# A change to a kernel

A Trainium2 kernel in Tile. Each change is traced through the code before it is run; then its result is given, and at the end why.

## The inputs

From the reference program:

~~~python
D_MODEL = 1024
BATCH = 1
SEQ = 256
DEPTH = 2
N_MIXERS = 2
N_NSA_LAYERS = (DEPTH + N_MIXERS - 1) // N_MIXERS
N_SSD_LAYERS = DEPTH // N_MIXERS
NSA_HEADS = 16
NSA_HEAD_DIM = 64
NSA_KV_GROUPS = 4
NSA_HEADS_PER_GROUP = NSA_HEADS // NSA_KV_GROUPS
COMP_BLOCK = 32
COMP_STRIDE = 16
COMP_HIDDEN = 256
SEL_BLOCK = 64
N_SELECT = 16
N_LOCAL_BLOCKS = 2
WINDOW = 512
N_BRANCHES = 3
WIN_Q_BLOCK = 128
SEL_Q_BLOCK = 16
NSA_Q_DIM = NSA_HEADS * NSA_HEAD_DIM
NSA_KV_DIM = NSA_KV_GROUPS * NSA_HEAD_DIM
NSA_PROJ_DIM = NSA_Q_DIM + 2 * N_BRANCHES * NSA_KV_DIM + NSA_HEADS * N_BRANCHES
SSD_EXPAND = 2
SSD_D_INNER = SSD_EXPAND * D_MODEL
SSD_HEAD_DIM = 64
SSD_HEADS = SSD_D_INNER // SSD_HEAD_DIM
SSD_GROUPS = 4
SSD_STATE = 128
SSD_CONV = 4
SSD_CHUNK = 128
SSD_CONV_DIM = SSD_D_INNER + 2 * SSD_GROUPS * SSD_STATE
SSD_PROJ_DIM = SSD_D_INNER + SSD_CONV_DIM + SSD_HEADS
FFN_HIDDEN = 2816
FFN_CONV = 3
RMS_EPS = 1e-6
NEG_INF = -1e30
SEL_FORCE = 1e9
DEPTH_2 = 1
CHUNK = 64
def setup_inputs(seed=0):
    out = dict(first_inputs(seed))
    for name, value in second_inputs(seed + 1).items():
        if name != "x":
            out[name + "_2"] = value
    return out
def setup_inputs(seed=0):
    import zlib
    import numpy as np
    out = dict(_drawn_inputs(seed))
    spreads = {}
    factors = {'ssd_conv_b': 2.93,
     'ssd_d': 3.053,
     'mem_norm_2': 35.19,
     'norm_pre_mix_2': 3.568,
     'norm_post_mix_2': 6.568,
     'norm_pre_ffn_2': 14.532,
     'norm_post_ffn_2': 91.483,
     'gdn_out_norm_2': 75.183}
    for name, (base, spread) in spreads.items():
        noise = np.random.default_rng([zlib.crc32(name.encode()), seed]).standard_normal(out[name].shape)
        drawn = base * np.exp(spread * noise) if base else spread * noise
        out[name] = __import__('jax').numpy.asarray(drawn.astype(out[name].dtype))
    for name, factor in factors.items():
        out[name] = (out[name] * factor).astype(out[name].dtype)
    return out
~~~

## The kernel

This version passes the check below. Parts that the changes do not touch are left out, as marked.

~~~python
from collections import deque
from contextlib import ExitStack, contextmanager
import numpy as np
import concourse.bass as bass
import concourse.bacc as bacc
import concourse.tile as tile
from concourse import mybir
F32 = mybir.dt.float32
F32R = mybir.dt.float32r
BF16 = mybir.dt.bfloat16
AF = mybir.ActivationFunctionType
ALU = mybir.AluOpType
AX = mybir.AxisListType
PSUM = bass.MemoryType.PSUM
P = 128
S = 256
D = 1024
KT = D // P
FFN = 2816
NPAIR = FFN // P
EPS = 1e-6
SLAB = 2048
# ... lines 23 to 29 stand in the diff
HOLD = 4
TAIL_IN = 1
NEXT = (("gain02", "ffn_up0"), ("gain10", "ssd_up"), ("gain12", "ffn_up1"), ("norm_pre_mix_2", "gdn_up"), ("norm_pre_ffn_2", "ffn_up2"))
NSA_OUT = 2
NF = (1.8, 4.3, 1.0, 1.7, 0.0, 25.4, 27.1, 36.4, 3.6, 0.6, 0.0, 1.7, 0.6, 0.0, 5.9, 0.0, 17.5, 0.6, 1.4, 1.6, 2.0, 0.0, 0.3, 0.9, 22.3, 0.7, 3.9, 10.1, 17.8, 8.3, 2.0, 7.7, 15.3)
ATT = 1
BF = (1.7, 1.8, 0.0, 1.5, 1.5, 9.5, 1.5, 1.3, 0.0, 1.5, 2.5, 9.5, 1.5, 2.5, 0.0, 1.5, 1.5, 0.0)
GF = (5.0, 5.3, 2.2, 0.0, 1.3, 0.0, 3.8, 0.0, 0.0, 5.2, 5.7, 2.6, 1.3, 0.0, 0.6, 0.0, 0.0, 0.8, 0.0, 2.5, 0.0, 0.0, 5.3, 0.9, 2.0, 0.3, 0.0, 9.0, 15.1, 28.2, 3.0, 6.1, 0.0, 0.0, 1.3, 0.2, 2.3, 0.9, 1.8, 0.0, 0.5, 0.9, 0.0, 1.3, 0.7, 1.3, 0.0, 0.0, 0.0, 4.0, 2.1, 1.2, 1.3, 0.0, 1.0, 0.0, 0.3, 1.2, 0.0, 0.0, 2.1, 9.5, 0.0, 19.3)
W_POOL = ()
W_AHEAD = 62
TAP = 9
TAPG = 0
LEAD_N = 108
LEAD_S = 53
LEAD_G = 99
W_FIRST = 88
SD = 3.4
# ... lines 47 to 52 left out
POOL_PG = 1
# ... lines 54 to 58 left out
def _consts():
    cols, at = [], 0
    def put(name, a):
# ... lines 62 to 67 left out
        cols.append(full)
# ... lines 69 to 72 left out
    same = (i[:, None] // 64 == i[None, :] // 64).astype(np.float32)
# ... lines 74 to 79 left out
    put("half", np.stack([i < 64, i >= 64], 1))
    put("neg16", -np.stack([i % 32 < 16, i % 32 >= 16], 1).astype(np.float32))
    put("pos16", np.stack([i % 32 < 16, i % 32 >= 16], 1))
# ... lines 83 to 102 left out
    cols, at = [], 0
# ... lines 104 to 203 left out
class Net:
# ... lines 205 to 209 left out
        self.wp = pool("wp", W_BUFS)
        self.xp = pool("xp", 1)
        self.np_ = pool("np", 2)
        self.pa = pool("pa", 4, space=PSUM)
        self.pb = pool("pb", 2, space=PSUM)
# ... lines 215 to 217 left out
        self.nlo = 0
        self.hold = ()
        self.rest = False
        self.pool_lo = 0
        self.lead = 0
        self.before_pool = None
# ... lines 224 to 226 left out
    def tail(self, what, n):
        full = [self.cp.tile([P, KT * 48], dt, tag=f"tail{i}", name=self.nm("tail")) for i, dt in enumerate((F32, F32R, F32R))]
        raw, hi, lo = [v[:, :KT * n].rearrange("p (k n) -> p k n", k=KT) for v in full]
        self.nc.sync.dma_start(full[0][:, :KT * n], self.ap[what])
        return raw, hi, lo, full[0]
    def nm(self, s):
        self.n += 1
        return f"{s}_{self.n}"
# ... lines 235 to 237 left out
        return self.pb.tile([P, 512], F32, tag=kind, name=self.nm(kind))
    def c(self, name, parts=P):
        o, n = CONST_COLS[name]
        return self.cst[:parts, o:o + n]
# ... lines 242 to 258 left out
    def add(self, label, gen):
        self.q.append((label, gen))
# ... lines 261 to 264 left out
    def pace(self):
        self.fill(self.paces.popleft())
# ... lines 267 to 275 left out
    def ahead(self, lead):
        before, self.lead = self.lead, lead
        with self.tc.high_priority(offset=lead):
# ... lines 279 to 283 left out
    def need(self, label):
        while label not in self.done:
            self._step()
        self.done.discard(label)
# ... lines 288 to 293 left out
    def raw(self, name, s, c):
        raw = self.wp.tile([P, 1024], F32, tag="raw", name=self.nm("raw"), bufs=RAW_BUFS)
        if name is not None:
            self.nc.sync.dma_start(raw, self.ap[name][s][:, 1024 * c:1024 * c + 1024])
        return raw
    def slab(self, name, s):
        return [self.halves(self.raw(name, s, c)) for c in range(2)]
    def first_slabs(self, name, tail, src):
        nc = self.nc
        raws = [[self.raw(None, s, c) for c in range(2)] for s in range(2)]
        ws = [[self.pair() for _ in range(2)] for _ in range(2)]
        nc.sync.dma_start(self.par0, self.ap["params"][:, :self.par0.shape[1]])
        for k in range(0, KT, 2):
            sl = slice(k * S, k * S + 2 * S)
# ... lines 308 to 310 left out
            if k == 0 and tail is not None:
                tail = self.tail(*tail)
        def prepare(k):
            sl = slice(k % 4 * S, k % 4 * S + 2 * S)
            for s in range(2):
                self.split(raws[s][k // 4][:, sl], *(w[:, sl] for w in ws[s][k // 4]))
            if k == 0 and tail is not None:
                self.split(*tail[:3])
# ... lines 319 to 331 stand in the diff
    def wk(self, w, k, cs):
        return [t.rearrange("p (k c) -> p k c", k=4)[:, k % 4, cs] for t in w[k // 4]]
    def mm3(self, ps, whi, wlo, xhi, xlo, start, stop):
        self.mm(ps, whi, xhi, start, False)
        self.mm(ps, whi, xlo, False, False)
        self.mm(ps, wlo, xhi, False, stop)
    def up(self, name, s, x, evac, tok=False):
        w = self.slab(name, s)
        ps = self.bank("u")
        for c in range(2):
            cs = slice(c * P, c * P + P)
            out = ps[:, c * S:c * S + S]
            for k in range(KT):
                if tok:
                    self.mm3(out, x.hi[k][:, cs], x.lo[k][:, cs], *self.wk(w, k, slice(0, S)), k == 0, k == KT - 1)
# ... lines 347 to 351 left out
    def down(self, w, accs, y, first, last, tts=(0, 1)):
        for tt in tts:
            ts = slice(tt * P, tt * P + P)
            for half in range(2):
                cs = slice(512 * half, 512 * half + 512)
                self.mm3(accs[2 * tt + half], y[0][:, ts], y[1][:, ts], w[0][:, cs], w[1][:, cs], first, last)
                yield 2 * tt + half
    def stat(self, ps, sq, first, last, ones=None):
        for tt in range(2):
            self.mm(ps[:, tt:tt + 1], sq[:, tt * P:tt * P + P], self.ones_d if ones is None else ones,
                    first and tt == 0, last and tt == 1)
    def rpow(self, ps, gain=1.0, eps=EPS, pool=None):
        nc = self.nc
        pool = pool or self.np_
        ms = pool.tile([P, 2], F32, tag="ms", name=self.nm("ms"))
        self.mean = nc.vector.tensor_scalar(ms, ps[:, :2], eps, None, op0=ALU.add)
        r = pool.tile([P, 2], F32, tag="rs", name=self.nm("rs"), bufs=3)
        self.before_pool = nc.gpsimd.tensor_tensor(r, ms, self.mhalf.to_broadcast([P, 2]), op=ALU.pow)
        if gain != 1.0:
            nc.vector.tensor_scalar(r, r, gain, None, op0=ALU.mult)
        return r
    def warm(self, n):
        ps = self.bank("u") if n else None
        for _ in range(n):
            self.mm(ps[:, :P], self.ones, self.ones)
    def rbank(self, r):
        pr = self.bank()
        for tt in range(2):
            self.mm(pr[:, tt * P:tt * P + P], r[:, tt:tt + 1].to_broadcast([P, P]), self.c("ident"))
        return pr
    @contextmanager
    def after(self, *instructions):
        with ExitStack() as st:
            for ins in instructions:
                st.enter_context(self.tc.issue_after(ins.ins))
            yield st
    @contextmanager
    def urgent(self):
# ... lines 390 to 397 stand in the diff
        more = self.stage < len(STAGES) - 1
        left = X()
        left.r = self.np_.tile([P, 2], F32, tag="xr", name=self.nm("xr"))
        ss, sh, ms, r = [self.np_.tile([P, n], F32, tag=f"post{i}", name=self.nm("post")) for i, n in enumerate((4, 2, 4, 2))]
        covered = len(self.q) > 0
        plain = more and not covered
        left.ws = [[], []]
        left.x = X()
        if more:
# ... lines 407 to 414 stand in the diff
            for k in range(4):
                self.tr(turned[half, tt][:, k * P:k * P + P], source[tt][half][:, k * P:k * P + P])
        def feature(k, tt):
            if tt == 0:
                for v, e in ((left.x.hi, "hi"), (left.x.lo, "lo")):
                    v.append(self.xp.tile([P, S], F32R, tag=f"x{e}{k}", name=self.nm(f"x{e}")))
            ts = slice(tt * P, tt * P + P)
            h, l = left.x.hi[k][:, ts], left.x.lo[k][:, ts]
            ps = turned[k // 4, tt][:, k % 4 * P:k % 4 * P + P]
            act = nc.scalar.activation(h, ps, AF.Copy, scale=self.pc(gain, k))
            return act, nc.vector.scalar_tensor_tensor(l, ps, self.pc(gain, k), h.bitcast(F32), op0=ALU.mult, op1=ALU.subtract)
        def stat(tt):
            one = slice(tt, tt + 1)
            junk = self.np_.tile([P, D], BF16, tag="psq", name=self.nm("psq"), bufs=2)
            nc.scalar.activation(junk, self.h[tt], AF.Square, scale=1 / 32, accum_out=sh[:, one])
            nc.vector.tensor_scalar(ms[:, 2 + tt:3 + tt], sh[:, one], EPS, None, op0=ALU.add)
            self.before_pool = nc.gpsimd.tensor_tensor(left.r[:, one], ms[:, 2 + tt:3 + tt], self.mhalf, op=ALU.pow)
        left.turn, left.feature, left.stat, left.covered = turn, feature, stat, covered
        source = [[self.h[tt][:, 512 * half:512 * half + 512] for half in range(2)] for tt in range(2)]
        if plain:
            for c, i in ((0, 0), (0, 1), (1, 0)):
                quarter(c, i)
        for tt in range(2):
            for n, (w, y) in enumerate(items):
                last = n == len(items) - 1
                for half in self.down(w, accs, y, False, last, (tt,)):
                    if last:
                        with self.urgent():
                            junk = self.np_.tile([P, 512], F32, tag="psq", name=self.nm("psq"), bufs=2)
                            if half == 3 and plain:
                                for k in range(4):
                                    feature(k, 0)
                            self.squared = nc.scalar.activation(junk, accs[half], AF.Square, scale=1 / 32, accum_out=ss[:, half:half + 1])
                    if last and half == 2 and plain:
                        turn(0, 0)
            if tt and plain:
                turn(1, 0)
            one = slice(tt, tt + 1)
            with self.urgent():
                t1 = []
# ... lines 455 to 460 stand in the diff
                    for k in range(4, KT):
                        feature(k, 0)
                for half in range(2):
                    h = self.h[tt][:, 512 * half:512 * half + 512]
# ... lines 465 to 472 stand in the diff
                    stat(tt)
                for tt in range(2):
                    for half in range(2):
                        hn = self.np_.tile([P, 512], F32, tag="t1", name=self.nm("hn"), bufs=4)
                        nc.vector.tensor_scalar(hn, source[tt][half], left.r[:, tt:tt + 1], None, op0=ALU.mult)
                        source[tt][half] = hn
            self.fill(BF[3 * self.stage + 2])
            turn(0, 0)
            self.drain()
            turn(1, 0)
            for c in range(2):
                for i in range(2):
                    quarter(c, i)
# ... lines 486 to 488 left out
    def enter(self, left, src, gain, name, evacs, tail=None, then=None):
        nc = self.nc
        x = X() if left is None else left.x
        self.nlo = 0
        if left is None:
            ws, prepare, tail = self.first_slabs(name, tail, src)
            self.start_rest()
            self.warm(WARM[2])
        else:
            ws = left.ws
            if not left.covered:
                x.r = left.r
            if tail is not None:
# ... lines 502 to 504 left out
        if left is None:
            st = self.bank()
        sqs = []
        def first(k):
            h = self.xp.tile([P, S], F32R, tag=f"xhi{k}", name=self.nm("xhi"))
            x.hi.append(h)
            return nc.scalar.activation(h, src[k // 2][:, k % 2], AF.Copy, scale=self.pc(gain, k))
        def second(k):
            l = self.xp.tile([P, S], F32R, tag=f"xlo{k}", name=self.nm("xlo"))
# ... lines 514 to 528 left out
        def by_token(k, tt):
# ... lines 530 to 532 left out
            whs = [self.wk(w, k, slice(0, S)) for w in ws]
# ... lines 534 to 541 left out
        def away(tt):
            for i, ps in enumerate(pss):
                if tt == 0:
                    rows.append(self.np_.tile([P, 512], F32, tag="t1", name=self.nm("rows"), bufs=4))
                nc.scalar.activation(rows[i][:, tt * S:tt * S + S], ps[:, tt * S:tt * S + S], AF.Copy,
                                     scale=1.0 if x.r is None else x.r[:, tt:tt + 1])
        def tails():
# ... lines 549 to 553 left out
            flat = tail[3][:n, :S]
            nc.scalar.activation(flat, ps[:n, :S], AF.Copy)
            yield
            x.tail = ps[:, S:]
            for tt in range(2):
                self.tr(x.tail[:, 64 * tt:64 * tt + n], flat[:, tt * P:tt * P + P])
        rest = tails()
        with self.urgent():
            for k in range(KT if left is None else 0):
# ... lines 563 to 566 left out
                products(k)
                if TAIL_IN and tail is not None:
                    next(rest)
        with self.urgent():
            for tt in range(0 if left is None else 2):
                for k in range(KT):
# ... lines 573 to 580 stand in the diff
                        away(0)
                if not left.covered:
                    left.stat(tt)
                if tt:
                    away(1)
        if tail is not None:
            self.add("tail", rest)
        if then is not None:
            then(x)
        self.fill(BF[3 * self.stage])
        if left is None:
# ... lines 592 to 596 left out
            for i, e in enumerate(evacs):
                ps = self.bank("acc")
                for c in range(2):
                    for tt in range(2):
                        self.tr(ps[:, c * S + tt * P:c * S + tt * P + P], rows[i][:, tt * S + c * P:tt * S + c * P + P])
                e(ps, turned)
# ... lines 603 to 609 stand in the diff
        if left is None:
            for e, ps in zip(evacs, pss):
                e(ps, x)
        if tail is not None:
            self.need("tail")
        return x
    def scaled(self, pool, ps, rb, tag="p", bufs=2):
        if rb is None:
            return ps.rearrange("p (c s) -> p c s", c=2)
        p = pool.tile([P, 2, S], F32, tag=tag, name=self.nm(tag), bufs=bufs)
        with self.tc.high_priority(offset=URGENT // 2):
            self.nc.vector.tensor_tensor(p, ps.rearrange("p (c s) -> p c s", c=2), rb[:, None, :].to_broadcast([P, 2, S]), op=ALU.mult)
        return p
    def conv(self, u, p, w, i, taps, bias=None, pool=None):
        nc = self.nc
        col = lambda t: self.pc(w, i * taps + t)
        if bias is None:
            nc.scalar.activation(u, p, AF.Copy, scale=col(taps - 1))
        else:
            nc.scalar.activation(u, p, AF.Identity, scale=col(taps - 1), bias=self.pc(bias, i))
        if pool is not None:
            nc.scalar.activation(pool, p, AF.Copy, scale=col(taps - 2))
        for sh in range(1 if pool is None else 2, taps):
            nc.vector.scalar_tensor_tensor(u[:, sh:], p[:, :S - sh], col(taps - 1 - sh), u[:, sh:], op0=ALU.mult, op1=ALU.add)
        if pool is not None:
            nc.gpsimd.tensor_add(u[:, 1:], u[:, 1:], pool[:, :S - 1])
    def silu2(self, out, u, th):
        self.nc.scalar.activation(th, u, AF.Tanh, scale=0.5)
        self.nc.vector.scalar_tensor_tensor(out, th, 1.0, u, op0=ALU.add, op1=ALU.mult)
    def softplus(self, pool, x, n, shape):
        nc = self.nc
        t = lambda s: pool.tile([P, n], F32, tag=f"sp{s}", name=self.nm("sp" + s), bufs=1)
        ab, e, z, w, p, o = t("ab"), t("e"), t("z"), t("w"), t("p"), t("o")
        nc.vector.scalar_tensor_tensor(ab, x, -1.0, x, op0=ALU.mult, op1=ALU.max)
        nc.scalar.activation(e, ab, AF.Exp, scale=-1.0)
# ... lines 645 to 655 left out
    def start(self):
# ... lines 657 to 668 left out
        self.ones = mk("ones", P, 1.0)
        self.ones_d = mk("ones_d", 1, 1.0 / D)
        self.ones_g = mk("ones_g", 1, 1.0 / (4 * 512))
        self.ones_1 = mk("ones_1", 1, 1.0)
        self.ones_h = self.cp.tile([P, 1], F32, tag="ones_h", name="ones_h")
        nc.scalar.activation(self.ones_h, self.ones[:, :1], AF.Copy, scale=1.0 / P)
        self.mhalf = mk("mhalf", 1, -0.5)
# ... lines 676 to 689 left out
    def ffn(self, i, conv, left, gain_pre, mem=None):
        nc = self.nc
        with self.tc.tile_pool(name=f"ffn{i}", bufs=3) as fp:
# ... lines 693 to 737 left out
    def nsa(self, left):
# ... lines 739 to 741 left out
        with self.tc.tile_pool(name="nsa", bufs=1) as ap:
# ... lines 743 to 747 left out
            kt = [t(f"kt{gp}", [P, 2, S]) for gp in range(2)]
# ... lines 749 to 811 left out
            two, b2 = t("fp", [P, 2, S]), t("gb", [P, S])
            a, th = two[:, 0], two[:, 1]
# ... lines 814 to 884 left out
            def gather(gp, qt):
# ... lines 886 to 924 left out
                qs = slice(qt * P, qt * P + P)
# ... lines 926 to 962 left out
    def ssd(self, left):
        nc = self.nc
        mm = self.mm
        with self.tc.tile_pool(name="ssd", bufs=1) as sp:
# ... lines 967 to 985 left out
            zs = lambda g, s, x: up(12 + 2 * g + s, x, gate(f"z{g}{s}"))
# ... lines 987 to 1043 left out
            def weights(g, i):
# ... lines 1045 to 1060 left out
                (nc.gpsimd if g in W_POOL else nc.vector).tensor_tensor(w, ee, cb[g][:, None, :].to_broadcast([P, 2, 3 * P]), op=ALU.mult)
                return w
            def mix(g, i, w, xdt):
                py = self.bank()
                for c in range(2):
                    for e in range(2):
                        mm(py[64 * e:64 * e + 64, c * P:S], xdt[:, c, 2 * i + e, :], w[:, e, c * S:c * S + S - c * P],
# ... lines 1068 to 1077 left out
            def normed(g):
# ... lines 1079 to 1085 left out
                rb = t("rg", [P, S], b=2)
                nc.scalar.activation(rb, pr[:, :S], AF.Copy)
                ys[g] = []
                for i in range(4):
                    yn, yhi, ylo = t("yn", [P, S], b=2), t("yhi", [P, S], F32R, b=5), t("ylo", [P, S], F32R, b=5)
                    nc.vector.scalar_tensor_tensor(yn, out[f"x{g}{i // 2}"][:, i % 2], self.pc("snw", 4 * g + i), rb,
                                                   op0=ALU.mult, op1=ALU.mult)
                    self.split(yn, yhi, ylo)
                    ys[g].append((yhi, ylo))
            self.pool_lo = POOL_G
            for g in range(4):
                xdt = t("xdt", [P, 2, 8, 64], b=2)
                if g == 0:
                    self.add("B1", up(2, x, convsilu("B1", 18)))
                cb[g] = products(g)
# ... lines 1101 to 1108 stand in the diff
                with self.tc.high_priority(offset=W_FIRST):
                    ws = [weights(g, 0)]
                if g == 0:
                    self.need("x01")
                self.fill(SQ[g])
                for c in range(2):
# ... lines 1115 to 1117 left out
                    nc.vector.tensor_tensor(xdt[:, c], ps.rearrange("p (h d) -> p h d", h=8),
                                            dth[:, c, 8 * g:8 * g + 8, None].to_broadcast([P, 8, 64]), op=ALU.mult)
                if g:
                    if g > 1:
                        self.need(f"o{g - 2}")
                    normed(g - 1)
                    self.add(f"o{g - 1}", project(g - 1))
                for i in range(5):
                    if 0 < i < 4:
                        with self.tc.high_priority(offset=W_FIRST):
                            ws.append(weights(g, i))
                    if i:
                        mix(g, i - 1, ws[i - 1], xdt)
                        if i > 2:
                            if g or i == 4:
                                self.need(f"z{g}{i - 3}")
# ... lines 1134 to 1136 left out
                if g < 3:
                    self.need(f"x{g + 1}1")
# ... lines 1139 to 1142 left out
            self.pool_lo = 0
            self.run(project(3))
            return self.leave(items, accs)
    def mem_kv(self, mp, kv, tokens):
        nc = self.nc
        t = lambda s, shape, dt=F32, b=1: mp.tile(shape, dt, tag=s, name=self.nm(s), bufs=b)
# ... lines 1149 to 1152 left out
        def prepare():
            for k in range(KT):
# ... lines 1155 to 1163 left out
                x.hi.append(h)
                x.lo.append(l)
# ... lines 1166 to 1171 left out
            x.rb = t("mrb", [P, S])
            nc.scalar.activation(x.rb, pr[:, :S], AF.Copy)
# ... lines 1174 to 1177 left out
        def keys(s):
            def evac(ps, x):
                nc.vector.tensor_tensor(self.mk[:, 2 * s:2 * s + 2], ps.rearrange("p (c s) -> p c s", c=2),
                                        x.rb[:, None, :].to_broadcast([P, 2, S]), op=ALU.mult)
            return evac
        def values(s):
            def evac(ps, x):
                for tt in range(2):
                    nc.scalar.activation(self.mv[:, tt, s * S:s * S + S], ps[:, tt * S:tt * S + S], AF.Copy, scale=x.r[:, tt:tt + 1])
# ... lines 1187 to 1190 left out
    def gdn(self, left):
        nc = self.nc
        self.paces = deque(GF)
        mm = self.mm
        with self.tc.tile_pool(name="gdn", bufs=1) as gp:
            t = lambda s, shape, dt=F32, b=1: gp.tile(shape, dt, tag=s, name=self.nm(s), bufs=b)
            spare = lambda tag, b, shape=[P, S]: self.np_.tile(shape, F32, tag=tag, name=self.nm("g" + tag), bufs=b)
            kn, qn = t("kn", [P, 8, S]), t("qn", [P, 8, S])
            kg, rw, bv = t("kg", [P, 2, 8, P]), t("rw", [P, 2, 8, P]), {}
            def conv2(o, i):
                def evac(ps, x):
# ... lines 1202 to 1208 stand in the diff
            x = self.enter(left, None, "norm_pre_mix_2", "gdn_up", [conv2(two(kn, 0), 8), conv2(two(kn, 1), 10)], ("gdn_ab", 16),
                           then=lambda x: (setattr(self, "pool_lo", POOL_E), self.add("k2", up(2, x, conv2(two(kn, 2), 12)))))
            self.pool_lo = POOL_PG
            self.need("k2")
            qm, ymem, zs = {}, [], []
            def q_mem(s):
# ... lines 1215 to 1220 left out
            def attention():
                ps_, pts_, yy = {}, {}, [None]
                def scores(h):
# ... lines 1224 to 1231 left out
                    for tt in range(2):
                        nc.scalar.activation(p[:, tt], p3[:, tt], AF.Exp, scale=rsc[:, tt:tt + 1], bias=mx[:, tt:tt + 1],
# ... lines 1234 to 1238 left out
                def turn(h):
                    pt = self.bank()
                    for k in range(2):
                        for tt in range(2):
                            self.tr(pt[:, k * S + tt * P:k * S + tt * P + P], ps_[h][:, tt, k * P:k * P + P])
                    pts_[h] = t("u", [P, 512], b=2)
                    nc.scalar.activation(pts_[h], pt, AF.Copy)
# ... lines 1246 to 1255 left out
                for h in range(4 + 2 * ATT):
# ... lines 1257 to 1259 left out
                    if 0 <= h - ATT < 4:
                        turn(h - ATT)
# ... lines 1262 to 1266 left out
            for tt in range(2):
                o = 64 * tt
                nc.scalar.activation(eb[:, tt], x.tail[:, o + 8:o + 16], AF.Exp, scale=-1.0)
                nc.vector.tensor_tensor(xa[:, 8 * tt:8 * tt + 8], x.tail[:, o:o + 8], self.pc("gdtb", 0, 8), op=ALU.add)
            sp = self.softplus(gp, xa, 16, None)
            ea, gg = t("ea", [P, 8]), t("gg", [P, 2, 8])
            nc.scalar.activation(ea, self.pc("galog", 0, 8), AF.Exp)
            nc.vector.scalar_tensor_tensor(gg, sp.rearrange("p (t h) -> p t h", t=2), -1.0,
                                           ea[:, None, :].to_broadcast([P, 2, 8]), op0=ALU.mult, op1=ALU.mult)
            beta, bh = t("beta", [P, 2, 8]), t("bh", [P, 2, 8])
            nc.vector.tensor_scalar(beta, eb, 1.0, None, op0=ALU.add)
            nc.vector.reciprocal(beta, beta)
            nc.vector.tensor_scalar(bh, beta, 0.5, None, op0=ALU.mult)
            self.run(up(3, x, conv2(two(kn, 3), 14)))
            self.run(up(16, x, q_mem(0)))
            self.add("m1", up(17, x, q_mem(1)))
            q = [up(4 + s, x, conv2(two(qn, s), 2 * s)) for s in range(4)]
            self.add("q3", chain(*q) if LATE else between(attention(), chain(*q), 3))
            ps = self.bank()
            for tt in range(2):
                mm(ps[:, 8 * tt:8 * tt + 8], self.c("triblk"), gg[:, tt])
                mm(ps[:, 16 + 8 * tt:24 + 8 * tt], self.c("oneblk"), gg[:, tt])
                for c in range(2):
                    o = 32 + 8 * (2 * tt + c)
                    mm(ps[:, o:o + 8], self.c("half")[:, c:c + 1].to_broadcast([P, P]), gg[:, tt])
            G, egl, gl, eG, beG = t("G", [P, 2, 8]), t("egl", [P, 2, 8]), t("gl", [P, 4, 8]), t("eG", [P, 2, 8]), t("beG", [P, 2, 8])
            flat = lambda a: a.rearrange("p t h -> p (t h)")
            nc.scalar.activation(flat(G), ps[:, :16], AF.Copy)
            nc.scalar.activation(flat(eG), ps[:, :16], AF.Exp)
# ... lines 1296 to 1302 stand in the diff
            cs = lambda tt, c: slice(tt * P + 64 * c, tt * P + 64 * c + 64)
            v3 = lambda ps: ps.rearrange("p (u j) -> p u j", u=8)
            cb = lambda n, k=16: self.c(n)[:, None, :].to_broadcast([P, k, 64])
            bc = lambda a, tt, n, hs=slice(0, 8): a[:, tt, hs, None].to_broadcast([P, hs.stop - hs.start, n])
            half = lambda a, tt: a[:, 8 * tt:8 * tt + 8]
# ... lines 1308 to 1314 left out
            self.pace()
            pg = each(lambda u, tt, h, c: (gg[rs(c), tt, h:h + 1].to_broadcast([64, 64]), self.c("tri")[rs(c), rs(c)]))
            ad = t("ad", [P, 2, 16, 64])
            dG, L = ad[:, 0], ad[:, 1]
            el, et = m("el"), m("et")
            for tt in range(2):
                nc.vector.tensor_tensor(half(dG, tt), pg[tt], bc(G, tt, 64), op=ALU.subtract)
            nc.vector.scalar_tensor_tensor(el, dG, 0.0, cb("upper"), op0=ALU.max, op1=ALU.max)
# ... lines 1323 to 1332 stand in the diff
                return rh
            def to_rows(src, n):
                ps = self.bank()
                for tt in range(2):
                    self.tr(ps[:n, tt * P:tt * P + P], src(tt))
                rh = rows(ps[:n, :S], n)
                self.pace()
# ... lines 1340 to 1346 stand in the diff
                    nc.scalar.activation(sq, a(h), AF.Square)
# ... lines 1348 to 1360 stand in the diff
                    ps = self.bank()
                    for c in range(2):
# ... lines 1363 to 1371 stand in the diff
            yf, tb = (spare(tag, 1).rearrange("p (a b) -> p a b", a=16) for tag in ("psum", "sqs"))
            quads = [(slice(32 * q, 32 * q + 32), 32 * (q % 2)) for q in range(4)]
            for qs, o in quads:
                for a in range(2):
                    nc.vector.tensor_scalar(xp[qs, :, 16 * a:16 * a + 16].rearrange("p j u -> p u j"),
                                            L[qs, :, o + 16 * a:o + 16 * a + 16], self.c("neg16")[qs, a:a + 1], None, op0=ALU.mult)
            nc.vector.transpose(yt.rearrange("p a b -> p (a b)"), xp.rearrange("p a b -> p (a b)"))
            nc.vector.tensor_add(yf, yt[:, :, :16], yt[:, :, 16:])
            pr = t("xp", [P, 16, 32]).rearrange("p a b -> p (a b)")
            nc.vector.memset(tb, 0.0)
            nc.vector.memset(tb.rearrange("p a b -> p (a b)")[:, ::17], 1.0)
            for i in range(1, 16):
# ... lines 1384 to 1389 stand in the diff
                for i in range(4):
                    self.tr(ps[:, i * P:i * P + P], kn[:, 4 * hg + i, tt * P:tt * P + P])
                p3 = ps.rearrange("p (h d) -> p h d", h=4)
                nc.vector.tensor_tensor(kg[:, tt, hs], p3, bc(egl, tt, P, hs), op=ALU.mult)
                for i in range(4):
                    h = 4 * hg + i
                    nc.scalar.activation(rw[:, tt, h], p3[:, i], AF.Copy, scale=beG[:, tt, h:h + 1])
                yield
            rG = to_rows(lambda tt: eG[:, tt], 8)
            self.need("q3")
# ... lines 1400 to 1408 left out
            def v_turn(s):
                ps = self.bank()
                for tt in range(2):
                    for c in range(2):
                        o = (2 * tt + c) * P
# ... lines 1414 to 1420 stand in the diff
                self.add("kt", k_turn(s // 2, s % 2))
# ... lines 1422 to 1450 stand in the diff
            lm, w = dG, el
            def level(name):
                for tt in range(2):
                    nc.vector.tensor_tensor(half(lm, tt), half(L, tt), cb(name, 8), op=ALU.mult)
            def copy(dst, pss):
                for tt in range(2):
                    nc.scalar.activation(half(dst, tt), pss[tt], AF.Copy)
            def minus(dst, pss):
                for tt in range(2):
                    nc.vector.tensor_tensor(half(dst, tt), half(dst, tt), pss[tt], op=ALU.subtract)
            level("lev16")
            copy(w, each(own(lm, U)))
            level("lev32")
            self.pace()
            p1 = each(own(T, w))
            self.pace()
            p2 = each(own(w, T))
            minus(U, p1)
            minus(T, p2)
            self.pace()
            copy(w, each(own(lm, U)))
            self.pace()
            pu = each(own(T, w))
            ub = t("ad", [P, 16, P])
            for c in range(2):
                nc.vector.memset(ub[rs(c), :, rs(1 - c)], 0.0)
            for tt in range(2):
                for c in range(2):
                    nc.vector.tensor_tensor(half(ub, tt)[rs(c), :, rs(c)], half(U, tt)[rs(c)], pu[tt][rs(c)], op=ALU.subtract)
            self.pace()
            nw = t("kn", [P, 16, P])
            for tt in range(2):
                for hg in range(2):
                    self.pace()
                    ps = self.bank()
                    for i in range(4):
                        h = 4 * hg + i
                        mm(ps[:, i * P:i * P + P], rw[:, tt, h], ub[:, 8 * tt + h])
                    nc.scalar.activation(nw[:, 8 * tt + 4 * hg:8 * tt + 4 * hg + 4], ps.rearrange("p (h d) -> p h d", h=4),
                                         AF.Copy, scale=-1.0)
            self.gains(gp, "el")
# ... lines 1492 to 1494 left out
            self.need("b3")
            sts = t("et", [P, 2, 4, P])
            pos = {}
            def scan(hg):
                H = [4 * hg + i for i in range(4)]
# ... lines 1500 to 1503 left out
                for n in range(4):
                    tt, c = n // 2, n % 2
                    old, new = sts[:, (n + 1) % 2], sts[:, n % 2]
                    vn = t(("xp", "yt")[n % 2], [P, 4, P])
# ... lines 1508 to 1512 left out
                    self.pace()
                    od = lambda h: pos[h][:, S + 64 * n:S + 64 * n + 64]
                    if n:
                        for i, h in enumerate(H):
                            mm(od(h), old[:, i], qn[:, h, 64 * n:64 * n + 64], False, False)
                    self.pace()
# ... lines 1519 to 1527 left out
                                                               op0=ALU.mult, op1=ALU.add)
                    for i, h in enumerate(H):
                        mm(od(h), vn[rs(c), i], Pt[rs(c), 8 * tt + h], False, n == 3)
                    self.pace()
            def norm(hg):
                H = [4 * hg + i for i in range(4)]
# ... lines 1534 to 1540 stand in the diff
                    for c in range(2):
                        bcast(rh, ps[:, c * S:c * S + S], i + c)
                    rb = t("u", [P, 2, S], b=2)
                    nc.scalar.activation(rb, ps.rearrange("p (c s) -> p c s", c=2), AF.Copy)
                    for c in range(2):
                        h = H[i + c]
                        y = spare("sq", 3)
                        nc.vector.scalar_tensor_tensor(y, o[:, i + c], self.pc("gon"), rb[:, c], op0=ALU.mult, op1=ALU.mult)
                        nc.vector.tensor_mul(zs[0][:, h], zs[0][:, h], y)
            scan(0)
            self.need("z1")
# ... lines 1552 to 1556 left out
            def prepared(k):
                if k % 2 == 0:
                    wd[0] = self.slab("gdn_out", k // 2)
                hi = self.xp.tile([P, S], F32R, tag=f"xhi{k % KT}", name=self.nm("yhi"))
                lo = self.xp.tile([P, S], F32R, tag=f"xlo{k % KT}", name=self.nm("ylo"))
                self.split(ymem[k - 8] if k >= 8 else zs[0][:, k], hi, lo)
# ... lines 1563 to 1574 left out
            self.pool_lo = 0
            return self.leave([prepared(k) for k in order[-LAST:]], accs)
def build(tc, ap, out, stages):
    with ExitStack() as ctx:
        ctx.enter_context(tc.manual_schedule(engines={mybir.EngineType.PE}))
# ... lines 1580 to 1582 left out
        left = None
# ... lines 1584 to 1586 left out
        with tc.tile_pool(name="kv0", bufs=1) as kv0:
# ... lines 1588 to 1592 left out
            with tc.tile_pool(name="kv1", bufs=1) as kv1:
                if "ffn1" in stages:
                    left = net.ffn(1, True, left, "gain12", kv1)
                if "gdn" in stages:
                    net.start_rest()
                    for i, kv in enumerate((kv0, kv1)):
                        if f"ffn{i}" not in stages:
                            with tc.tile_pool(name="mem", bufs=1) as mp:
# ... lines 1601 to 1622 left out
~~~

## The check

Each version is built for the chip and then run in the instruction-level simulator with its race detector on. The run must end, and the outputs must be finite and agree with the reference within bounds. A version can fail by a data race, a semaphore race, a deadlock, NaN or inf, wrong values, a read of memory that it has not written, or a refusal by the build. The simulator fills memory that was never written with NaN and refuses most reads of bytes that still belong to an earlier tile. Tile gives a tile its slot at its first write; tiles of one tag take their slots in the order in which the code first writes them, while other ready work may be reordered; a deadlock over slots is found when the kernel is built. The race detector takes semaphore waits and drains, with what follows from them, as order. Queue order serves between TensorE's matmuls and transposes, except in the row-tile case below; on another engine it does not order a compute instruction's write after an earlier compute instruction's read, whatever the distance. It also counts as data races, when nothing orders them, two engines on one PSUM bank and 32-partition quadrant, reads included; two matmuls from different row tiles of one tiling mode into one bank and quadrant; and two Pool instructions in which different Q7 cores both read or both write the same 16 partitions, the cores being counted from each operand's start partition. A wait on an engine's compute instruction covers its earlier compute instructions. Most reads of SBUF or PSUM bytes last written under another tensor's name are refused, padding included.

## Change 1, to the kernel above

~~~diff
--- before.py
+++ after.py
@@ -23,7 +23,7 @@
 LAG = 4
 LAST = 3
 WARM = (4, 8, 16)
-RAW_BUFS = 4
+RAW_BUFS = 5
 W_BUFS = 6
 STAGES = ("nsa", "ffn0", "ssd", "ffn1", "gdn", "ffn2")
 URGENT = 2000
@@ -319,13 +319,13 @@
         return ws, prepare, tail
     def pair(self):
         return [self.wp.tile([P, 1024], F32R, tag=f"w{e}", name=self.nm(f"w{e}")) for e in ("hi", "lo")]
-    def halves(self, raw, on_pool=False):
+    def halves(self, raw):
         hi, lo = self.pair()
         self.nlo += 1
         with self.after(*self.hold) as st:
             st.enter_context(self.tc.high_priority(offset=W_AHEAD))
-            pool = on_pool or self.pool_lo and self.nlo % self.pool_lo == 0
-            if pool and not on_pool and self.before_pool is not None:
+            pool = self.pool_lo and self.nlo % self.pool_lo == 0
+            if pool and self.before_pool is not None:
                 st.enter_context(self.tc.issue_after(self.before_pool.ins))
             self.split(raw, hi, lo, self.nc.gpsimd if pool else None)
         return hi, lo
@@ -390,8 +390,8 @@
         E = mybir.EngineType
         with self.tc.manual_schedule(engines={E.Activation, E.DVE, E.Pool}), self.tc.high_priority(offset=URGENT):
             yield
-    def gains(self, pool, tag="gains"):
-        self.gain_row = pool.tile([P, D], F32, tag=tag, name=self.nm("gains"))
+    def gains(self, pool, tag="gains", bufs=1):
+        self.gain_row = pool.tile([P, D], F32, tag=tag, name=self.nm("gains"), bufs=bufs)
         self.nc.sync.dma_start(self.gain_row, self.ap["post_gains"][self.stage])
     def leave(self, items, accs):
         nc = self.nc
@@ -407,8 +407,8 @@
             gain, name = NEXT[self.stage]
             self.hold = ()
             self.pool_lo = 0
-        def quarter(c, i, pool=False):
-            left.ws[i].append(self.halves(self.raw(name, i, c), pool))
+        def quarter(c, i):
+            left.ws[i].append(self.halves(self.raw(name, i, c)))
         turned = {}
         def turn(half, tt):
             turned[half, tt] = self.bank()
@@ -455,6 +455,8 @@
                 for half in range(2):
                     t1.append(self.np_.tile([P, 512], F32, tag="t1", name=self.nm("t1"), bufs=4))
                     nc.vector.tensor_tensor(t1[half], accs[2 * tt + half], self.gain_row[:, 512 * half:512 * half + 512], op=ALU.mult)
+                if plain and tt == 0:
+                    quarter(1, 1)
                 nc.vector.scalar_tensor_tensor(ms[:, one], ss[:, 2 * tt:2 * tt + 1], EPS, ss[:, 2 * tt + 1:2 * tt + 2], op0=ALU.add, op1=ALU.add)
                 nc.gpsimd.tensor_tensor(r[:, one], ms[:, one], self.mhalf, op=ALU.pow)
                 if tt and plain:
@@ -465,8 +467,6 @@
                     self.added = nc.vector.scalar_tensor_tensor(h, t1[half], r[:, one], h, op0=ALU.mult, op1=ALU.add)
                     if not more:
                         nc.sync.dma_start(self.out[:, D * tt + 512 * half:D * tt + 512 * half + 512], h)
-                if plain and tt == 0:
-                    quarter(1, 1, True)
         if covered:
             with self.urgent():
                 for tt in range(2):
@@ -573,8 +573,8 @@
                     if tt or left.covered:
                         new = left.feature(k, tt)
                     by_token(k, tt)
-                    if tt == 0 and k in (4, 6):
-                        left.turn(k // 2 - 2, 1)
+                    if tt == 0 and k > 5:
+                        left.turn(k - 6, 1)
                     if tt == 1 and k == HOLD:
                         self.hold = new
                     if tt and k == 5:
@@ -603,7 +603,7 @@
         self.fill(BF[3 * self.stage + 1])
         if x.r is not None:
             pr = self.rbank(x.r)
-            x.rb = self.np_.tile([P, S], F32, tag="rb", name=self.nm("rb"))
+            x.rb = self.np_.tile([P, S], F32, tag="rb", name=self.nm("rb"), bufs=1)
             with self.urgent():
                 nc.scalar.activation(x.rb, pr[:, :S], AF.Copy)
         self.hold = ()
@@ -1101,8 +1101,9 @@
                 if g < 3:
                     for s in range(2):
                         self.add(f"x{g + 1}{s}", xs(g + 1, s, x))
+                if g == 3:
+                    self.gains(sp, "xdt", 2)
                 if g == 1:
-                    self.gains(sp)
                     self.add("C1", up(3, x, convsilu("C1", 22)))
                 for s in range(g == 0, 2):
                     self.add(f"z{g}{s}", zs(g, s, x))
@@ -1202,7 +1203,7 @@
                     p, u = self.scaled(gp, ps, x.rb), t("u", [P, 2, S], b=2)
                     for c in range(2):
                         self.conv(u[:, c], p[:, c], "gcw", i + c, 4, pool=spare("sq", 3) if c < TAPG else None)
-                    self.silu2(o() if callable(o) else o, u, t("th", [P, 2, S], b=2))
+                    self.silu2(o() if callable(o) else o, u, t("th", [P, 2, S]))
                 return evac
             up = lambda s, x, e: self.up("gdn_up", s, x, e)
             two = lambda a, s: a[:, 2 * s:2 * s + 2]
@@ -1296,7 +1297,6 @@
             nc.scalar.activation(flat(gl), ps[:, 32:64], AF.Exp)
             nc.vector.tensor_sub(flat(egl), ps[:, 16:32], flat(G))
             nc.scalar.activation(egl, egl, AF.Exp)
-            nc.vector.tensor_mul(beG, beta, eG)
             m = lambda s: t(s, [P, 16, 64])
             units = [(tt * 8 + h, tt, h, c) for tt in range(2) for h in range(8) for c in range(2)]
             rs = lambda c: slice(64 * c, 64 * c + 64)
@@ -1323,10 +1323,8 @@
             nc.scalar.activation(el, el, AF.Exp, scale=-1.0)
             nc.vector.scalar_tensor_tensor(et, dG, 0.0, cb("lower"), op0=ALU.min, op1=ALU.min)
             nc.scalar.activation(et, et, AF.Exp)
-            for tt in range(2):
-                nc.vector.tensor_tensor(half(el, tt), half(el, tt), bc(beta, tt, 64), op=ALU.mult)
             def rows(ps, n):
-                rh = t("rh", [40, S], F32R, b=2)
+                rh = self.np_.tile([40, S], F32R, tag="rb", name=self.nm("rh"), bufs=1)
                 nc.vector.memset(rh.bitcast(F32), 0.0)
                 nc.scalar.activation(rh[:n], ps, AF.Copy)
                 nc.vector.tensor_sub(rh[32:32 + n], ps, rh.bitcast(F32)[:n])
@@ -1340,7 +1338,7 @@
                 return rh
             def bcast(rh, ps, mth):
                 mm(ps, self.sel8[:, mth:mth + 1].to_broadcast([40, P]), rh)
-            def sums(a, n, ones, add, gain):
+            def sums(a, n, ones, add, by=None):
                 ps = self.bank()
                 for h in range(n):
                     sq = spare("sq", 3)
@@ -1348,13 +1346,15 @@
                     for tt in range(2):
                         o = tt * n + h
                         mm(ps[:, o:o + 1], sq[:, tt * P:tt * P + P], ones)
-                ms, r = t("l2m", [P, 16], b=2), t("l2r", [P, 16], b=2)
-                nc.vector.tensor_scalar(ms[:, :2 * n], ps[:, :2 * n], add, None, op0=ALU.add)
-                nc.gpsimd.tensor_tensor(r[:, :2 * n], ms[:, :2 * n], self.mhalf.to_broadcast([P, 2 * n]), op=ALU.pow)
-                if gain != 1.0:
-                    nc.vector.tensor_scalar(r[:, :2 * n], r[:, :2 * n], gain, None, op0=ALU.mult)
-                self.pace()
-                return to_rows(lambda tt: r[:, tt * n:tt * n + n], n)
+                ms, r = t("l2m", [P, 2, n], b=2), t("l2r", [P, 2, n], b=4)
+                flat2 = lambda v: v.rearrange("p t h -> p (t h)")
+                if by is None:
+                    nc.vector.tensor_scalar(flat2(ms), ps[:, :2 * n], add, None, op0=ALU.add)
+                else:
+                    nc.vector.tensor_tensor(ms, ps[:, :2 * n].rearrange("p (t h) -> p t h", t=2), by, op=ALU.mult)
+                    nc.vector.tensor_scalar(flat2(ms), flat2(ms), add, None, op0=ALU.add)
+                nc.gpsimd.tensor_tensor(flat2(r), flat2(ms), self.mhalf.to_broadcast([P, 2 * n]), op=ALU.pow)
+                return r
             def scale(a, rh):
                 for h in range(0, 8, 2):
                     self.pace()
@@ -1363,9 +1363,17 @@
                         bcast(rh, ps[:, c * S:c * S + S], h + c)
                     nc.vector.tensor_tensor(two(a, h // 2), two(a, h // 2), ps.rearrange("p (c s) -> p c s", c=2), op=ALU.mult)
             self.pace()
-            scale(kn, sums(lambda h: kn[:, h], 8, self.ones_1, 4 * EPS, 1.0))
-            self.pace()
+            self.pool_lo = 0
+            rk = sums(lambda h: kn[:, h], 8, self.ones_1, 4 * EPS)
             pk = each(lambda u, tt, h, c: (kn[:, h, cs(tt, c)], kn[:, h, cs(tt, c)]))
+            brk, bhr = t("brk", [P, 2, 8]), t("bhr", [P, 2, 8])
+            chain_first = ExitStack()
+            chain_first.enter_context(self.tc.high_priority(offset=URGENT // 2))
+            nc.vector.tensor_mul(flat(bhr), flat(bh), flat(rk))
+            nc.vector.scalar_tensor_tensor(flat(brk), flat(bhr), 2.0, flat(rk), op0=ALU.mult, op1=ALU.mult)
+            nc.vector.tensor_mul(flat(beG), flat(brk), flat(eG))
+            for tt in range(2):
+                nc.vector.tensor_tensor(half(el, tt), half(el, tt), bc(brk, tt, 64), op=ALU.mult)
             for tt in range(2):
                 nc.vector.tensor_tensor(half(L, tt), pk[tt], half(el, tt), op=ALU.mult)
             xp, yt = t("xp", [P, 16, 32]), t("yt", [P, 16, 32])
@@ -1384,6 +1392,7 @@
                 p3 = pr[:, :i * i].rearrange("p (c j) -> p c j", c=i)
                 nc.vector.tensor_tensor(p3, tb[:, :i, :i], yf[:, :i, i][:, None, :].to_broadcast([P, i, i]), op=ALU.mult)
                 nc.vector.tensor_reduce(tb[:, :i, i], p3, axis=AX.X, op=ALU.add)
+            chain_first.close()
             def k_turn(tt, hg):
                 hs = slice(4 * hg, 4 * hg + 4)
                 ps = self.bank()
@@ -1414,7 +1423,7 @@
                         self.tr(ps[:, o:o + P], vv[s][:, c, tt * P:tt * P + P])
                 for tt in range(2):
                     nc.vector.tensor_tensor(bv[:, tt, 2 * s:2 * s + 2], ps[:, tt * S:tt * S + S].rearrange("p (h d) -> p h d", h=2),
-                                            bc(bh, tt, P, slice(2 * s, 2 * s + 2)), op=ALU.mult)
+                                            bc(bhr, tt, P, slice(2 * s, 2 * s + 2)), op=ALU.mult)
                 yield
             for s in range(4):
                 self.add(f"v{s}", v_slab(s))
@@ -1422,29 +1431,32 @@
                 if s:
                     self.add(f"b{s - 1}", v_turn(s - 1))
             self.pace()
-            scale(qn, sums(lambda h: qn[:, h], 8, self.ones_1, 4 * EPS, 128 ** -0.5))
-            self.pace()
+            rq, rq2 = t("rq", [P, 2, 8]), t("rq2", [P, 2, 8])
+            nc.vector.tensor_scalar(rq, sums(lambda h: qn[:, h], 8, self.ones_1, 4 * EPS), 128 ** -0.5, None, op0=ALU.mult)
+            nc.vector.tensor_mul(rq2, rq, rq)
             Pt = m("Pt")
             pq = each(lambda u, tt, h, c: (kn[:, h, cs(tt, c)], qn[:, h, cs(tt, c)]))
             for tt in range(2):
                 nc.vector.tensor_tensor(half(Pt, tt), pq[tt], half(et, tt), op=ALU.mult)
             scale(qn, rG)
-            T, U = m("et"), m("U")
-            for dst, view in ((T, tb), (U, tb.rearrange("p c i -> p i c"))):
-                d2, z = t("xp", [P, 16, 2, 16]), t("yt", [P, 16, 32])
-                nc.vector.tensor_copy(d2, view[:, :, None, :].to_broadcast([P, 16, 2, 16]))
-                nc.vector.transpose(z.rearrange("p a b -> p (a b)"), d2.rearrange("p a b c -> p (a b c)"))
-                nc.vector.memset(dst, 0.0)
-                for qs, o in quads:
-                    for a in range(2):
-                        nc.vector.tensor_scalar(dst[qs, :, o + 16 * a:o + 16 * a + 16],
-                                                z[qs, :, 16 * a:16 * a + 16].rearrange("p c u -> p u c"),
-                                                self.c("pos16")[qs, a:a + 1], None, op0=ALU.mult)
+            self.pool_lo = POOL_PG
+            with self.tc.high_priority(offset=URGENT // 2):
+                T, U = m("et"), m("U")
+                for dst, view in ((T, tb), (U, tb.rearrange("p c i -> p i c"))):
+                    d2, z = t("xp", [P, 16, 2, 16]), t("yt", [P, 16, 32])
+                    nc.vector.tensor_copy(d2, view[:, :, None, :].to_broadcast([P, 16, 2, 16]))
+                    nc.vector.transpose(z.rearrange("p a b -> p (a b)"), d2.rearrange("p a b c -> p (a b c)"))
+                    nc.vector.memset(dst, 0.0)
+                    for qs, o in quads:
+                        for a in range(2):
+                            nc.vector.tensor_scalar(dst[qs, :, o + 16 * a:o + 16 * a + 16],
+                                                    z[qs, :, 16 * a:16 * a + 16].rearrange("p c u -> p u c"),
+                                                    self.c("pos16")[qs, a:a + 1], None, op0=ALU.mult)
             def z_slab(s):
                 def evac(ps, x):
                     if not zs:
                         zs.append(t("rw", [P, 8, S]))
-                    self.silu2(two(zs[0], s), self.scaled(gp, ps, x.rb), t("th", [P, 2, S], b=2))
+                    self.silu2(two(zs[0], s), self.scaled(gp, ps, x.rb), t("th", [P, 2, S]))
                 return evac
             self.add("b3", v_turn(3))
             self.pace()
@@ -1534,7 +1546,10 @@
                 o = t("U", [P, 4, S])
                 for i, h in enumerate(H):
                     nc.scalar.activation(o[:, i], pos[h][:, S:], AF.Copy)
-                rh = sums(lambda i: o[:, i], 4, self.ones_h, EPS, 0.5)
+                r = sums(lambda i: o[:, i], 4, self.ones_h, EPS, rq2[:, :, 4 * hg:4 * hg + 4])
+                nc.vector.scalar_tensor_tensor(r, r, 0.5, rq[:, :, 4 * hg:4 * hg + 4], op0=ALU.mult, op1=ALU.mult)
+                self.pace()
+                rh = to_rows(lambda tt: r[:, tt], 4)
                 for i in range(0, 4, 2):
                     self.pace()
                     ps = self.bank()
~~~

### Trace

1. Hunks in order.
 - `RAW_BUFS` goes 4 to 5: tag "raw" gains 4 KiB.
 - `halves`/`quarter` lose the Pool argument. `gains` takes `bufs`.
 - `quarter(1, 1)` moves before the `ms` write of tt 0.
 - `turn(.., 1)` moves from k = 4, 6 to k = 6, 7.
 - `x.rb` gets one buffer.
 - The SSD gains move to tag "xdt", at g == 3.
 - GDN "th" gets one buffer. `rh` moves to `np_` tag "rb" with one buffer.
 - `sums` returns the [P, 2, n] power without rows and without `pace`. kn and qn are no longer normalised; `brk`, `bhr`, `rq`, `rq2` carry the factors.
 - The block inverse is given priority. `norm` applies `rq`.
 - Several `self.pace()` calls disappear, with `GF` unchanged.

2. Space. In GDN, raw adds 4096 B. `rh` gives back 2 x 1024, "th" 2048 and "rb" 1024. The small new tiles are [P, 2, 8], 64 B each before padding, so growth there is nil or near it. SSD exchanges a 4 KiB "gains" for raw's 4 KiB. The NSA total cannot be formed.

3. `quarter(1, 1)` in `leave`. Does DVE now block on a weight slot that PE frees too late? The tag has six pairs; if three belong to the last items and three to quarters, the fourth quarter waits for item 0's tt = 1 matmuls. PE runs those before `turn(0, 0)`, which stands at `last and half == 2`, and they use `accs[2]` and `accs[3]`, not the tt = 0 results. PE therefore advances and the slot frees. `pool_lo` is 0 there, so no Pool branch is taken. Closed.

4. The turns. `feature(0, 1)` first reads `turned[0, 1]` after the whole tt = 0 loop, and both turns stand before it. A later turn holds its bank for less time. Closed.

5. `gains(sp, "xdt", 2)`. First writes run xdt0, xdt1, xdt2, gain_row, xdt3, since the DMA precedes the xdt3 multiply. Slots are 0, 1, 0, 1, 0. gain_row waits for `mix(1, 3)` and xdt3 for `mix(2, 3)`, both earlier on PE. Both shapes are 4096 B. Closed.

6. "rb" with one buffer, shared by `x.rb` and `rh`. Would `rG` wait for an `x.rb` that later z evacuations read? `BF[3 * self.stage + 2]` is nonzero (9.5) for stages 1 and 3, the fill of the `covered` branch. That fits stage 3 leaving covered, in which case `left.x.r` is not set by `enter` and GDN makes no `x.rb`. The default in `X` is left out. Within GDN, `rG` is last read by `scale(qn, rG)`, before either `norm`. No cycle shows.

7. Algebra. With k = rk·kn, u' = rk·u needs L' with row factor beta·rk². `brk` is bh·rk·2·rk, which is beta·rk². Values take bh·rk (`bhr`), and `beG` is beta·rk²·eG. kg and Pt use raw kn, which consumes u' correctly. In `norm`, the squares times `rq2` plus EPS, to the power -1/2, times 0.5·rq, equals the old normalisation. `beG`, `bhr` and `brk` are all written before their readers are traced. `rk` has four buffers. Operands are SBUF on Pool, and at most one PSUM input on DVE. Values agree.

8. Paces. `self.paces.popleft()` consumes one `GF` entry per call, and `GF` has 64. The visible old calls are: 1 before `pg`; 1 + 1 + 1 + 4 + 1 for kn; 1 for `rG`; 1 + 1 + 1 + 4 + 1 for qn; 4 for `scale(qn, rG)`; 1 after b3; 4 in the levels; 1 after `ub`; 4 in `nw`; 24 in the scans; 8 in the norms. That is 64, the whole tuple. The kn path loses 7 and the qn path loses 7, so 50 are used and every later call receives an earlier entry.

9. Does any later code depend on the fills? `rw` is written only in the queued `k_turn`. Its reader is `mm(ps[:, i * P:i * P + P], rw[:, tt, h], ub[:, 8 * tt + h])`. Between `self.add("kt", ...)` and that line no `need` is printed, and the printed lines are continuous there. `need("b3")` comes only after the `nw` loop. The queue is v0, kt, v1, kt, b0, v2, kt, b1, v3, kt, b2, b3; the fourth kt, `k_turn(1, 1)`, writes the part read by the last `nw` trip.

10. Budget after `need("q3")`. The old entries up to the first `nw` matmul are 5.7, 2.6, 1.3, 0, 0.6, 0, 0, 0.8, 0, 2.5, 0, 0, 5.3, 0.9, 2.0, 0.3, 0, 9.0, 15.1: a sum of 46.1. The other trips add 28.2 + 3.0 + 6.1, making 83.4. The new entries, numbers 4 to 15, are 0, 1.3, 0, 3.8, 0, 0, 5.2, 5.7, 2.6, 1.3, 0, 0.6: 20.5. The other trips add 0, 0, 0.8, reaching 21.3.

11. How much work precedes `k_turn(1, 1)`? One slab is 2 x 8 x 3 = 48 matmuls of 256 columns. At the warm gap that the Trainium skill's TensorE page gives, N / 2.4 + 2.5 ns, one is about 109 ns and a slab about 5.2 µs (bf16 rate). Four v slabs are about 21, with three k turns and two v turns on top: about 23 or more. The unit of `fill` is left out. As a test, the old entries 33 to 64 sum to 53.2, while four z slabs plus 13 down items of 12 matmuls of 512 columns cost about 21 + 33. Microseconds fit. 21.3 is then short of the last `k_turn`, narrowly; overshoot of a fill step could cover the gap.

12. Consequence if short. `nw = t("kn", ...)` takes kn's only slot, so the first ACT write of nw waits for every reader of kn, including a `k_turn(1, 1)` traced later, in `need("b3")`. On PE the four nw products come first and each fills a `self.bank()`. None can be evacuated. `pa` has four buffers; the default kind of `bank` is left out, but if it is that tag, the `k_turn` transposes need a fifth bank, and PE stops before the instruction that would release kn. That is a cycle over slots, found in the build. With a spare bank, the last trip would instead read `rw` bytes not yet written.

13. Other places. With `th` single, the tanh write waits for the DVE read before it, which is no cycle. `chain_first` opens and closes around DVE work. `pool_lo` is restored before the inverse copies.

14. Weighing. Arithmetic, slots in SSD and `leave`, and the row buffer close. The open fault is the lost paces, which leave the queued `k_turn` short of its unguarded reader. It rests on the estimated unit of `fill` and on the bank kind. The forecast is a slot deadlock in the build, ahead of an unwritten read in the simulator.

Verdict before the run: it deadlocks (chance of passing: 42 in 100).

### Result

The version deadlocked.

~~~text
DeadlockException: Deadlock detected!
Tile rh_2210_12023 (needed by I-12024, InstMemset from kernel.py::1328) is waiting for a slot of tag 'rb' of pool 'np' (bufs=1); all of that tag's slots are held by rh_2181_11867.
Tile whi_2132_11597 (needed by I-11599, InstActivation from kernel.py::292) is waiting for a slot of tag 'whi' of pool 'wp' (bufs=6); all of that tag's slots are held by whi_2076_11185, whi_2103_11399, whi_2106_11405, whi_2114_11490, whi_2117_11496, whi_2129_11591.
Tile kn_2084_11297 (needed by I-11309, InstActivation from kernel.py::1501) is waiting for a slot of tag 'kn' of pool 'gdn' (bufs=1); all of that tag's slots are held by kn_1853_9636.
Tile b_2087_11316 (needed by I-11317, InstMatmult from kernel.py::254) is waiting for a slot of tag 'b' of pool 'pb' (bufs=2); all of that tag's slots are held by b_2085_11304, b_2086_11310.
Tile raw_2233_12097 (needed by I-12098, InstDMACopy from kernel.py::297) is waiting for a slot of tag 'raw' of pool 'wp' (bufs=5); all of that tag's slots are held by raw_2131_11595, raw_2144_11699, raw_2147_11705, raw_2215_12038, raw_2218_12044.
If the tiles on a line above must be live at the same time, raise bufs= for their tag or give some of them another tag.
  line 1634, in kernel: nc = make(arrays)
  line 1627, in make: with tile.TileContext(nc) as tc:
~~~

## Trying a fix

Steps 9 to 12 found this: `kn_2084` is `nw`, waiting on `kn_1853`, which `k_turn(1, 1)` still reads. `b_2085` and `b_2086` await evacuation, so the third product's `b_2087` blocks PE. A unique label and a `need` before `nw` supply the missing order.

~~~diff
--- before.py
+++ after.py
@@ -1428,5 +1428,5 @@
             for s in range(4):
                 self.add(f"v{s}", v_slab(s))
-                self.add("kt", k_turn(s // 2, s % 2))
+                self.add(f"kt{s}", k_turn(s // 2, s % 2))
                 if s:
                     self.add(f"b{s - 1}", v_turn(s - 1))
@@ -1491,4 +1491,5 @@
                     nc.vector.tensor_tensor(half(ub, tt)[rs(c), :, rs(c)], half(U, tt)[rs(c)], pu[tt][rs(c)], op=ALU.subtract)
             self.pace()
+            self.need("kt3")
             nw = t("kn", [P, 16, P])
             for tt in range(2):
~~~

Every k turn is now traced before the first `nw` product, so kn's readers and the writers of `rw` precede it on PE whatever the paces give. The shared label would have let `need` return after the first turn. No space is added. The waits for rh, whi and raw look like followers of the stopped PE. The risk is a second fault: later fills still take earlier `GF` entries, and left-out tiles in the scans may depend on them. Chance of passing: 82 in 100.

The patched version passed the check.

The run confirms that tracing every k turn before `nw` removes the slot cycle with `GF` left as it was; the rh, whi and raw waits went with it. The writers of `rw` are ACT copies, so they do not themselves stand on PE: their transposes precede the products there, and each product waits for the copy it reads. The run does not prove the remaining paces well placed, and the patched version was not run on a chip. The patch cures the fault, giving up the freedom to trace the k turns, and the work queued ahead of the last one, among the `nw` products. `GF` still has 14 unused entries, which could be retuned.

## Why change 1 failed

The deciding rule is that Tile gives a one-buffer slot to the next tile only after the earlier tile's readers, while PE keeps program order (`manual_schedule(engines={mybir.EngineType.PE})`). A reader that stands on PE behind an instruction that waits for that slot, directly or through another tile, can never release it. Here the third product waits for a bank, the ACT copy that would free one waits for kn's slot, and the last k turn's transposes stand behind that product.

Before the change the fills had protected these lines: 46.1 through the first `nw` trip and 83.4 through the fourth, against 20.5 and 21.3 after it. No `need` did. The `need` alone supplies the order now, with `GF` unchanged.

On a chip. The build stops while the instructions are being ordered, so no program exists and nothing reaches a chip.

The trace in hindsight. The forecast was right. Steps 8 to 10 decided it, and step 12 drew the cycle. Recounted, 64 old paces, 50 new, and the sums 46.1, 83.4, 20.5, 21.3 and 53.2 all hold. One supposition of step 12 does not hold: that `bank` draws on `pa`, so that the turns "need a fifth bank". Tag 'b' is in `pb` with two buffers, so PE stops at the third `nw` product. Step 11's unit of `fill` was a guess, and no printed line supports its 13 down items: `order` and the length of `ymem` are left out, while eight heads of `zs[0]` and four memory heads would suggest 12 items, 9 of them before the last three. Step 6 rested on the left-out `X`. Step 12's second fault, an unwritten `rw` read given a spare bank, is absent from the patched version too: `self.need("kt3")` traces that write first.

To carry over. When a change removes calls that pop a positional schedule such as `GF`, recount which entry each remaining call gets. Then check that queued readers of a tile on an engine kept in program order are still traced before any instruction on that engine that waits directly or indirectly for the tile's slot. Fill amounts can give that order, but a `need` gives it whatever the amounts are.
